# A change to a kernel

A Trainium2 kernel in raw Bass. Each change is traced through the code before it is run; then its result is given, and at the end why.

## The inputs

From the reference program:

~~~python
D_MODEL = 1024
BATCH = 1
SEQ = 256
DEPTH = 2
GRID_W = 64
CTX_LEN = 256
Q_BLOCK = 128
ROPE_BASE = 10000.0
EPS = 1e-6
MLA_HEADS = 8
MLA_NOPE = 64
MLA_ROPE = 32
MLA_QK = MLA_NOPE + MLA_ROPE
MLA_V = 64
MLA_Q_RANK = 384
MLA_KV_RANK = 256
GQA_HEADS = 8
GQA_KV_HEADS = 2
GQA_GROUP = GQA_HEADS // GQA_KV_HEADS
GQA_DIM = 64
FOUR_GROUPS = 4
FOUR_GROUP_DIM = 128
FOUR_WIDTH = FOUR_GROUPS * FOUR_GROUP_DIM
D_FF = 2816
CONV_W = 3
N_BRANCH = 3
KV_COLS = MLA_KV_RANK + MLA_ROPE + 2 * GQA_KV_HEADS * GQA_DIM
Q_COLS = MLA_Q_RANK + GQA_HEADS * GQA_DIM
FOUR_START = KV_COLS + Q_COLS
GATE_START = FOUR_START + FOUR_WIDTH
IN_COLS = GATE_START + N_BRANCH * D_MODEL
A_HEADS = 8
A_HEAD_DIM = 64
A_WIDTH = A_HEADS * A_HEAD_DIM
DILATED_PATTERNS = ((128, 1), (512, 4), (2048, 16))
A_HALF_STEPS = 64
A_BLOCK = 64
REL_BUCKETS = 32
REL_MAX_DISTANCE = 1024
B_HEADS = 4
B_KEY_DIM = 128
B_VAL_DIM = 256
B_K_WIDTH = B_HEADS * B_KEY_DIM
B_V_WIDTH = B_HEADS * B_VAL_DIM
CHUNK = 32
def setup_inputs(seed=0):
    out = dict(first_inputs(seed))
    for name, value in second_inputs(seed + 1).items():
        if name != "x":
            out[name + "_2"] = value
    return out
def setup_inputs(seed=0):
    import zlib
    import numpy as np
    out = dict(_drawn_inputs(seed))
    spreads = {}
    factors = {'ctx': 2.968,
     'b_mod': 3.808,
     'g_norm1': 8.0,
     'g_norm2': 6.056,
     'g_cq': 8.0,
     'g_ckv': 8.0,
     'g_qn_mla': 8.0,
     'g_kn_mla': 8.0,
     'g_qn_gqa': 8.0,
     'g_kn_gqa': 8.0,
     'conv_b': 8.0,
     'gla_gate_up_2': 2.674,
     'gla_gate_bias_2': 7.741,
     'gla_norm_2': 28.764,
     'hgrn_lower_bounds_2': 8.0,
     'hgrn_norm_2': 25.542,
     'rel_bias_2': 8.0}
    for name, (base, spread) in spreads.items():
        noise = np.random.default_rng([zlib.crc32(name.encode()), seed]).standard_normal(out[name].shape)
        drawn = base * np.exp(spread * noise) if base else spread * noise
        out[name] = __import__('jax').numpy.asarray(drawn.astype(out[name].dtype))
    for name, factor in factors.items():
        out[name] = (out[name] * factor).astype(out[name].dtype)
    return out
~~~

## The kernel

This version passes the check below. Parts that the changes do not touch are left out, as marked.

~~~python
from contextlib import ExitStack
import concourse.bass as bass
import numpy as np
from concourse import mybir
F32 = mybir.dt.float32
F32R = mybir.dt.float32r
U32 = mybir.dt.uint32
ALU = mybir.AluOpType
ACT = mybir.ActivationFunctionType
AX = mybir.AxisListType
P = 128
D = 1024
KD = D // P
SEQ = 256
DEPTH = 2
EPS = 1e-6
LN_EPS = 1e-5
HEADS = 8
NOPE, ROPE, MLA_QK, MLA_V = 64, 32, 96, 64
Q_RANK, KV_RANK = 384, 256
GQA_KV, GQA_DIM = 2, 64
# ... lines 22 to 37 left out
GATE_RANK = 16
MIX = A_WIDTH + B_HEADS * B_VAL
KM = MIX // P
AT_QA, AT_KA, AT_VA, AT_QB, AT_KB, AT_VB = 0, 512, 1024, 1536, 2048, 2560
AT_LR, AT_GATE_AB = 3584, 3616
C_HEADS, C_DIM = 12, 128
C_WIDTH = C_HEADS * C_DIM
GROUP = 2
C_GROUPS = C_HEADS // GROUP
CHUNK = 32
# ... lines 48 to 50 left out
BUCKETS = 32
MASKED = -1e30
RING = 2
PAIRS = 2
MERGE_ROWS = 18
SLOT = MERGE_ROWS * P
COLS = 256
CHUNK8 = KD * COLS
WIDE = 512
WIDE_ROWS = CHUNK8 // WIDE
DOWN_ROWS = (4, 4, 4, 4, 3, 3)
AFTER_DOWN = tuple(WIDE * k for k in DOWN_ROWS[1:] + (WIDE_ROWS,))
OUT_PARTS = 3
GEMM_BANKS = 4
SHEET_ROWS = [109, 88, 109, 88, 52, DEPTH * MOD_TILES, 2 * KD]
T_TAP0, T_TAP1, T_G1, T_G2, T_CKV, T_CQ = 0, 44, 88, 96, 104, 106
T_TAP2, T_CONVB = 0, 44
T_GATE_BIAS, T_GLA, T_HGRN, T_LB = 0, 8, 16, 28
C_SHEET = len(SHEET_ROWS) - 1
FIRST_MOD = 2 * D // COLS
# ... lines 71 to 76 left out
class Units:
    def __init__(self):
        self.turn, self.made, self.reads = 0, 0, [0] * GEMM_BANKS
# ... lines 80 to 85 left out
    def event(self):
        self.made += 1
        return self.made_now()
# ... lines 89 to 93 left out
    def enter(self, i, banks, events):
        per = [0] * GEMM_BANKS
        for j in range(banks):
            per[(self.turn + j) % GEMM_BANKS] += 1
        self.loop = (i, events, per, self.made, list(self.reads))
    def leave(self, times):
        _, events, per, made, reads = self.loop
        assert self.made - made == events and [a - b for a, b in zip(self.reads, reads)] == per
        self.made = made + times * events
        self.reads = [r + times * p for r, p in zip(reads, per)]
        self.loop = None
class Tally:
    def __init__(self, sem):
        self.sem, self.n, self.loop = sem, 0, None
    def next(self, by=1):
        self.n += by
        return self.now()
# ... lines 111 to 113 left out
    def enter(self, i, per):
        self.loop = (i, per, self.n)
    def leave(self, times):
        _, per, n = self.loop
        assert self.n - n == per, (self.n - n, per)
        self.n, self.loop = n + times * per, None
class Ring:
    def __init__(self, sems):
        self.n, self.landed = 0, [Tally(s) for s in sems]
    def next(self, loads=1):
        s = self.n % RING
        self.n += 1
        return s, self.landed[s].next(16 * loads)
    def enter(self, i, loads):
        per = [0] * RING
        for j, k in enumerate(loads):
            per[(self.n + j) % RING] += 16 * k
        [t.enter(i, p) for t, p in zip(self.landed, per)]
        self.body = len(loads)
    def leave(self, times):
        [t.leave(times) for t in self.landed]
        self.n += self.body * (times - 1)
def items_of(layer):
    return 4 if layer < DEPTH - 1 else 2
# ... lines 138 to 148 left out
def two_block_kernel(nc, a, out):
    ctx = ExitStack()
    with ctx:
        def sb(name, shape, dt=F32):
            return ctx.enter_context(nc.sbuf_tensor(name, shape, dt))
        def sem(name):
            return ctx.enter_context(nc.semaphore(name))
        pb = [ctx.enter_context(nc.psum_tensor(f"bank{i}", [P, 512], F32)) for i in range(8)]
# ... lines 157 to 161 left out
        cols = sb("cols", [P, len(SHEET_ROWS), max(SHEET_ROWS)])
# ... lines 163 to 166 left out
        eps = sb("eps", [P, 4])
        small = sb("small", [P, 96])
        lbv = sb("lbv", [P, 3, C_HEADS])
# ... lines 170 to 172 left out
        RAW, SPLIT, ACTS, X = (sum(SIZES[:i]) for i in range(4))
# ... lines 174 to 193 left out
        raw_w = view(RAW, RING, SLOT)
        w_co, w_fi = parts("weights", SPLIT, PAIRS, SLOT)
        hT = parts("normed", ACTS, KD, 512)
        squares = view(X, 4 * D)
        xn = view(X + 4096, 2, D)
        affine = view(X + 6144, 2, KD, P)
# ... lines 200 to 244 left out
        resets = view(ACTS + 7168, 512)
        ones = view(ACTS + 7680, P)
        tri = nc.alloc_sbuf_tensor_at("tri", [P, 2, P], U32, offset=arena_at + 4 * (ACTS + 7840))
        y2T = parts("mixed", X, KM, SEQ)
# ... lines 249 to 258 left out
        up_sb = shaped(rows(2 * GATE_RANK, X + 16384, 2 * 512), (2, 512))
# ... lines 260 to 271 left out
        first_loaded = sem("first_loaded")
        x_loaded, ctx_loaded, loaded = sem("x_loaded"), sem("ctx_loaded"), sem("loaded")
        landed = [sem(f"weights_landed{i}") for i in range(RING)]
        first_landed = [sem(f"first_landed{i}") for i in range(RING, FIRST_MOD)]
        coarse_ready, fine_ready = sem("coarse_ready"), sem("fine_ready")
        gemm_done = sem("gemm_done")
        bank_read = [sem(f"bank_read{i}") for i in range(GEMM_BANKS)]
        dve_done, act_done = sem("dve_done"), sem("act_done")
        banks_cleared = sem("banks_cleared")
        silu_ready, diff_ready, diff_saved = sem("silu_ready"), sem("diff_ready"), sem("diff_saved")
        mid_ready, mid_coarse = sem("mid_ready"), sem("mid_coarse")
        mod_ready, gates_saved, gates_loaded = sem("mod_ready"), sem("gates_saved"), sem("gates_loaded")
        x_done = sem("x_done")
        zeros_ready, gains_ready, tables_ready, gqa_ready = sem("zeros_ready"), sem("gains_ready"), sem("tables_ready"), sem("gqa_ready")
        roots_ready, xn_ready = sem("roots_ready"), sem("xn_ready")
        h_coarse, h_ready, act_coarse = sem("h_coarse"), sem("h_ready"), sem("act_coarse")
        h_half, h_even, odd_ready = sem("h_half"), sem("h_even"), sem("odd_ready")
        ukv_loaded, uq_loaded, dft_loaded = sem("ukv_loaded"), sem("uq_loaded"), sem("dft_loaded")
        raw_ready, sq_ready, ssh_ready = sem("raw_ready"), sem("sq_ready"), sem("ssh_ready")
        rsh_ready, nrm_ready = sem("rsh_ready"), sem("nrm_ready")
        scores_done, max_done, exp_done = sem("scores_done"), sem("max_done"), sem("exp_done")
        pT_done, pT_copied, biased = sem("pT_done"), sem("pT_copied"), sem("biased")
        conv_mid, silu_done, m_done = sem("conv_mid"), sem("silu_done"), sem("m_done")
        bias_loaded, up_cleared, up_loaded = sem("bias_loaded"), sem("up_cleared"), sem("up_loaded")
        tri_loaded, ln_loaded, ln_root = sem("tri_loaded"), sem("ln_loaded"), sem("ln_root")
        abs_ready, lng_ready, gate_ready = sem("abs_ready"), sem("lng_ready"), sem("gate_ready")
        d_ready, exps_ready = sem("d_ready"), sem("exps_ready")
        qe_ready, kd_ready, qd_ready = sem("qe_ready"), sem("kd_ready"), sem("qd_ready")
# ... lines 300 to 311 stand in the diff
        def _(pe):
            u = Units()
            ring = Ring(landed)
            fine = Tally(fine_ready)
            seen = {s: Tally(s) for s in (xn_ready, h_ready, h_even, nrm_ready, gqa_ready, exp_done, pT_copied, biased, m_done,
# ... lines 317 to 324 left out
            def split_weights(k, n, loads=1):
                ring.next(loads)
                p = fine.n % PAIRS
                pe.wait_ge(fine_ready, fine.next())
                slot_release.append(("fine", fine.n))
                return [w[:, p, 0:k * n].rearrange("p (k n) -> p k n", k=k) for w in (w_co, w_fi)]
# ... lines 331 to 335 left out
            def end(mm):
                mm.then_inc(gemm_done, 1)
                u.event()
# ... lines 339 to 373 left out
            def token_rows(o, acts, a0, t, w, k_rows, n, first, last):
                for k in range(k_rows):
                    mm = three(o, [v[:, a0 + k, t * P:(t + 1) * P] for v in acts], [v[:, k, 0:n] for v in w],
                               first and k == 0, last and k == k_rows - 1)
                return mm
# ... lines 379 to 381 left out
            def wide_product(acts, tiles, loads=1, last_row=None):
                accs = []
# ... lines 384 to 442 left out
            def norm(nt, project=False, started=0):
                for t in range(nt):
                    if t >= started:
                        xn_transposes(t)
                    if project and t == 1:
                        w = split_weights(KD, COLS)
                    if project and t >= 1:
                        seen_next(h_ready)
                        token_product(hT, t - 1, w, COLS)
                if project:
                    seen_next(h_ready)
                    token_product(hT, nt - 1, w, COLS)
# ... lines 455 to 488 left out
            def heads_prep(l):
# ... lines 490 to 504 left out
                following = products(*tiles[0])
                for s, (kind, t) in enumerate(tiles):
                    copied = following
                    if s + 1 < len(tiles):
                        following = products(*tiles[s + 1])
# ... lines 510 to 596 left out
            def merge(l):
# ... lines 598 to 606 left out
                with pe.Fori(0, KD // 2) as i:
                    enter_loop(i, 12, 14, [3, 4, 3, 4], True)
                    for _ in range(2):
# ... lines 610 to 612 left out
                        second = split_weights(MERGE_ROWS, P, 4)
# ... lines 614 to 628 left out
            def ffn_up(l):
# ... lines 630 to 633 left out
                def pair(head=False):
                    for first in range(2):
                        w = split_weights(KD, COLS)
                        if head and first == 0 and n > SEQ:
                            accs = [begin() for _ in range(2)]
# ... lines 639 to 659 left out
            def ffn_down(l):
                nt = items_of(l)
                made = seen[m_done].n
                parts_n = len(DOWN_ROWS)
                with pe.Fori(0, D // WIDE) as i:
                    enter_loop(i, nt, parts_n - 1 + nt, [1] * parts_n, True)
                    k0, accs = 0, []
# ... lines 667 to 760 left out
            def scan_out(V, v, banks, scored):
                evacuated(scored)
                units = GROUP * V // P
# ... lines 764 to 784 left out
            held = pb[4:6]
            def out_part(part, accs):
                w = split_weights(WIDE_ROWS, WIDE)
                for t in range(2):
                    mm = token_rows(accs[t][:, :], y2T, WIDE_ROWS * part, t, w, WIDE_ROWS, WIDE, part == 0, part == OUT_PARTS - 1)
                    if part == OUT_PARTS - 1:
# ... lines 791 to 796 stand in the diff
            for _ in range(4):
                features()
            for _ in range(2):
# ... lines 800 to 834 left out
            rest = [begin() for _ in range(2)]
            out_part(0, rest)
            scan_norm(B_VAL, norm_bufs[1])
            seen_next(y_ready)
# ... lines 839 to 846 stand in the diff
            tokens()
            for _ in range(3):
                features()
            for g in range(C_GROUPS):
# ... lines 851 to 860 left out
                if not more:
                    rest = [begin() for _ in range(2)]
# ... lines 863 to 867 left out
                if gates:
                    for _ in range(2):
                        features()
            seen_next(y_ready, 2)
# ... lines 872 to 879 stand in the diff
            ring = Ring(landed)
            coarse = Tally(coarse_ready)
            done = Tally(act_done)
            seen = {s: Tally(s) for s in (x_done, h_ready, h_even, raw_ready, ssh_ready, max_done, pT_done, mid_ready, lng_ready,
# ... lines 884 to 889 left out
            def take():
                b = u.bank()
                act.wait_ge(gemm_done, u.event())
                return b, pb[b]
            def skip(n=1):
                for _ in range(n):
                    u.bank()
                    u.event()
            def read(ins, b):
                ins.then_inc(bank_read[b], 1)
            def step(ins):
                ins.then_inc(act_done, 1)
                done.next()
            def settle():
                act.wait_ge(act_done, done.now())
# ... lines 905 to 908 left out
            def seen_next(s, by=1):
                act.wait_ge(s, seen[s].next(by))
# ... lines 911 to 913 left out
            def split(size, loads=1, ahead=0):
                s, v = ring.next(loads)
                act.wait_ge(landed[s], v)
                act.wait_ge(gemm_done, u.made_now() + ahead)
                p = coarse.n % PAIRS
                nc.scalar.copy(w_co[:, p, 0:size], raw_w[:, s, 0:size]).then_inc(coarse_ready, 1)
                coarse.next()
# ... lines 921 to 932 left out
            def sqrt_table():
                step(nc.scalar.activation(small[:, 94:95], eps[:, 0:1], ACT.Sqrt))
            def squares_of_x(tiles):
                for t in tiles:
                    step(nc.scalar.activation(squares[:, t * D:(t + 1) * D], x_tok[:, t, :], ACT.Square, accum_out=small[:, t:t + 1]))
# ... lines 938 to 951 stand in the diff
                    if t >= 2 and not second:
                        act.wait_ge(h_ready, before + t - 1)
                    elif t >= 2:
                        seen_next((h_even, h_ready)[t % 2])
                    b, ps = take()
                    for k in range(4):
                        m = nc.scalar.activation(affine[:, t % 2, k, :], ps[:, k * P:(k + 1) * P], ACT.Identity,
                                                 scale=mod_gain[:, l, second, k, t // 2:t // 2 + 1],
                                                 bias=mod_t[:, l, 3 * KD * second + k, t // 2:t // 2 + 1])
                        if k < 3:
                            step(m)
                    read(m, b)
# ... lines 964 to 969 stand in the diff
                        settle()
                        roots_of_x(t + 2, t + 3)
                    skip()
                    if t == l == second == 0:
                        skip(2)
                    if not second:
                        if t == nt - 1:
                            split(CHUNK8)
                        if t >= 1:
                            copy_out(proj[:, t - 1, 0:COLS], n=COLS)
                if not second:
                    copy_out(proj[:, nt - 1, 0:COLS], n=COLS)
                if second:
                    seen[h_even].next()
                    seen[h_ready].next()
                else:
                    seen[h_ready].next(nt)
# ... lines 987 to 1223 left out
            def ffn_down(l):
                nt = items_of(l)
                parts_n = len(DOWN_ROWS)
# ... lines 1227 to 1253 left out
            updates = 0
# ... lines 1255 to 1309 left out
            def scan_norm(banks, scale, bufs=norm_bufs[0]):
                osb, osq, _ = bufs
                seen_next(scan_read)
                if bufs is norm_bufs[0]:
                    act.wait_ge(y_ready, seen[y_ready].n)
# ... lines 1315 to 1325 left out
            def rest_taken():
                for _ in range(2):
                    u.bank()
                u.event()
            def out_tail(following):
                split(CHUNK8)
                u.event()
# ... lines 1333 to 1344 stand in the diff
            turn_x()
            split(CHUNK8)
            copy_out(lrT, 2 * GATE_RANK, SEQ)
            for dst in (qaT, kaT):
                for c in range(2):
                    features(ACT.Copy, lambda j: dst[:, 2 * c + j, :])
# ... lines 1351 to 1356 stand in the diff
                for d in range(2):
                    z = zt[:, d, :]
# ... lines 1359 to 1387 left out
            for grp in range(2):
# ... lines 1389 to 1397 left out
                if grp == 1:
                    scan_root(B_VAL)
                    split(CHUNK8)
                scan_norm(pb[6:8], 1.0, norm_bufs[grp])
# ... lines 1402 to 1409 stand in the diff
            def log_gates(g):
                for d in range(2):
# ... lines 1412 to 1462 left out
        def _(dve):
            u = Units()
            done = Tally(dve_done)
            coarse = Tally(coarse_ready)
            slots = [0]
            seen = {s: Tally(s) for s in (roots_ready, sq_ready, rsh_ready, scores_done, exp_done, silu_done, conv_mid,
                                          h_coarse, h_even, odd_ready, act_coarse, abs_ready, kd_ready, qd_ready)}
            n_x, n_max, n_bias = [0], [0], [0]
            def take():
                b = u.bank()
                dve.wait_ge(gemm_done, u.event())
                return b, pb[b]
            def skip(n=1):
                for _ in range(n):
                    u.bank()
                    u.event()
            def read(ins, b):
                ins.then_inc(bank_read[b], 1)
            def step(ins):
                ins.then_inc(dve_done, 1)
                done.next()
            def settle():
                dve.wait_ge(dve_done, done.now())
            def link(ins):
                step(ins)
                settle()
# ... lines 1489 to 1492 left out
            def seen_next(s, by=1):
                dve.wait_ge(s, seen[s].next(by))
# ... lines 1495 to 1501 stand in the diff
                nc.vector.tensor_tensor(w_fi[:, p, 0:size], raw_w[:, s, 0:size], w_co[:, p, 0:size].bitcast(F32),
                                        ALU.subtract).then_inc(fine_ready, 1)
# ... lines 1504 to 1512 left out
            def later():
                b = u.bank()
                return b, u.event(), u.reads_now(b)
            def made(unit):
                dve.wait_ge(gemm_done, unit[1])
# ... lines 1518 to 1527 left out
            def mod_units(last=False):
                units = [later()] if noted[0] > FIRST_MOD else []
                noted[0] += 1
                return units if last else units + [later()]
            def mod_chunk(units=None, last=False):
                units = units or mod_units(last)
# ... lines 1534 to 1545 left out
            def xn_of(t):
                nc.vector.tensor_scalar(xn[:, t % 2, :], x_tok[:, t, :], small[:, 8 + t:9 + t], None, ALU.mult).then_inc(xn_ready, 1)
            def norm_begin(t0, t1):
                seen_next(roots_ready)
# ... lines 1550 to 1555 stand in the diff
                    if t >= started:
                        norm_begin(t, t + 1)
                        xn_of(t)
# ... lines 1559 to 1569 stand in the diff
                    unit = later()
                b, ps = made(unit)
                reads = unit[2]
                used.append(unit[1])
                if second and t >= 2 and t % 2 == 0:
                    seen_next(h_even)
                if t >= 1 and not second:
                    skip()
                for k in range(4, 8):
                    m = nc.vector.tensor_scalar(affine[:, t % 2, k, :], ps[:, (k - 4) * P:(k - 3) * P],
                                                mod_gain[:, l, second, k, t // 2:t // 2 + 1],
                                                mod_t[:, l, 3 * KD * second + k, t // 2:t // 2 + 1], ALU.mult, ALU.add)
                    if k < 7:
                        step(m)
                read(m, b)
                dve.wait_ge(bank_read[b], reads)
                settle()
                at = slice(t * P, (t + 1) * P)
                if second and t % 2 == 0:
# ... lines 1589 to 1595 stand in the diff
            def project(l):
                for c in range(COLS, AT_TAIL, WIDE):
                    fine(CHUNK8)
                    u.event()
# ... lines 1600 to 1628 left out
            def latents(l):
                full = items_of(l)
                used = []
# ... lines 1632 to 1651 left out
            def heads_prep(l):
# ... lines 1653 to 1672 left out
                def rotate_mla(s):
                    kind, t = tiles[s]
                    part = raw[s % 2].rearrange("p (h d) -> p h d", h=HEADS)[:, :, NOPE:MLA_QK].rearrange("p h (f e) -> p h f e", f=2)
                    return rotate(lambda f: part[:, :, f, :], part, rope_mla[:, int(kind == "k"), 2 * t:2 * t + 2, :], HEADS, ROPE // 2)
                def rotate_gqa(s):
# ... lines 1678 to 1681 left out
                    half = GQA_DIM // 2
# ... lines 1683 to 1819 left out
            def add_to_x(use, t, c, s, b, ps, k):
                gates, pieces = gate_b[use], piece[use]
                read(nc.vector.tensor_tensor(pieces[:, k % 2, :], ps[:, 0:WIDE], gates[:, s, bass.ds(c, WIDE)], ALU.mult), b)
                dve.wait_ge(bank_read[b], u.reads_now(b))
                xs = x_tok[:, t, bass.ds(c, WIDE)]
                nc.vector.tensor_tensor(xs, xs, pieces[:, k % 2, :], ALU.add).then_inc(x_done, 1)
                n_x[0] += 1
            def mix_out(l):
# ... lines 1828 to 1836 stand in the diff
                        if c == D // WIDE - 1 and 1 <= t <= 2:
                            dve.wait_ge(x_done, n_x[0] - 1)
                            norm_begin(t - 1, t)
                            xn_of(t - 1)
            def ffn_up(l):
# ... lines 1842 to 1855 left out
                def pair(f):
# ... lines 1857 to 1860 left out
                    for j in range(2):
# ... lines 1862 to 1864 left out
                        nc.vector.tensor_tensor(mT[:, bass.ds(f + j, 1), 0:n], conv_a[:, j, 0:n], conv_v[:, j, 0:n],
                                                ALU.mult).then_inc(mid_ready, 1)
                pair(0)
                times = D_FF // COLS // 2
                with dve.Fori(0, times) as i:
# ... lines 1870 to 1877 left out
                    for c in counts:
                        c.leave(times)
                slots[0] += 4 * (times - 1)
# ... lines 1881 to 1901 stand in the diff
                step(nc.vector.memset(eps[:, j:j + 1], e))
            nc.vector.memset(small[:, 95:96], 0.0).then_inc(mid_ready, 1)
            nc.vector.memset(gain_cols[:, :, :], 1.0).then_inc(gains_ready, 1)
            skip()
# ... lines 1906 to 1922 left out
            nc.vector.memset(small[:, 95:96], 0.0).then_inc(diff_ready, 1)
# ... lines 1924 to 1930 left out
            first_unit = later()
            first_row(7)
            mod_out(later(), 0, 6, 2)
            settle()
            dve.wait_ge(bank_read[(u.turn - 1) % GEMM_BANKS], u.reads_now((u.turn - 1) % GEMM_BANKS))
# ... lines 1936 to 1942 stand in the diff
                    dve.wait_ge(diff_saved, 16)
                heads_prep(l)
                attend(l)
                if l == 0:
# ... lines 1947 to 1949 left out
                    for layer, second in ((0, 1), (1, 0)):
                        step(gains(layer, second))
                    gains(1, 1).then_inc(mod_ready, 1)
                fine(SLOT)
                fourier(l)
# ... lines 1955 to 1969 stand in the diff
                        fine_of(xT, 4 * half, 4, t * P, P)
            def chunk(following=CHUNK8, units=2):
                fine(following)
                skip(units)
            scans = [0]
            def decays(d, g):
# ... lines 1976 to 1982 left out
                ref, end = (CHUNK // 2 - 1, CHUNK - 1) if d == 0 else (CHUNK // 2, 0)
                shape = [P, GROUP * CHUNKS, CHUNK]
                nc.vector.tensor_tensor(lv, rv[:, :, end:end + 1].to_broadcast(shape), rv, ALU.subtract).then_inc(d_ready, 1)
                nc.vector.tensor_tensor(mv, rv, rv[:, :, ref:ref + 1].to_broadcast(shape), ALU.subtract).then_inc(d_ready, 1)
# ... lines 1987 to 1994 left out
                nc.vector.tensor_tensor(far[:, :, 0:8:7], far[:, :, 1:7:5], total[:, :, 1:7:5], ALU.add).then_inc(d_ready, 1)
            def factors(d, scan, q, k):
                run, mid, last, inv, span2, span3 = decay[d]
                dve.wait_ge(exps_ready, 5 * scan + 4)
                nc.vector.tensor_tensor(last, last, k, ALU.mult).then_inc(kd_ready, 1)
# ... lines 2000 to 2036 left out
            def scan_norm(V, f0, gain0, gates, bufs=norm_bufs[0]):
                osb, _, rsd = bufs
                nv = V // P
                units = GROUP * nv
# ... lines 2041 to 2050 left out
                split_here([v[:, f0:f0 + units, :] for v in y2T],
                           osb[:, 0:units * SEQ].rearrange("p (f t) -> p f t", f=units)).then_inc(y_ready, 1)
# ... lines 2053 to 2062 left out
            def out_tail(l, norm, rest, following):
                fine(CHUNK8)
                u.event()
                norm()
                u.event()
# ... lines 2068 to 2085 stand in the diff
                    dve.wait_ge(ln_root, 2 * l + t + 1)
                    for at in halves:
                        xs = x_tok[:, t, at]
                        step(nc.vector.scalar_tensor_tensor(out=xs, in0=xs, scalar=small[:, 72 + 2 * t:73 + 2 * t], in1=lnb[:, 0, at],
                                                            op0=ALU.subtract, op1=ALU.mult))
                    seen_next(roots_ready)
                    link(nc.vector.reciprocal(small[:, 82 + t:83 + t], small[:, 80 + t:81 + t]))
                    for at in halves:
                        xs = x_tok[:, t, at]
                        nc.vector.scalar_tensor_tensor(out=xs, in0=xs, scalar=small[:, 82 + t:83 + t], in1=lnb[:, 1, at],
# ... lines 2096 to 2101 stand in the diff
                for h in range(B_HEADS):
                    b, ps = take()
                    at = T_GATE_BIAS + d * B_HEADS + h
# ... lines 2105 to 2110 stand in the diff
                chunk()
                if ab_filled[0] == 3:
                    for d in range(2):
                        seen_next(abs_ready)
                        z = gate_ab[:, d, :, :]
                        nc.vector.scalar_tensor_tensor(out=z, in0=z, scalar=0.0, in1=zt[:, d, :].rearrange("p (h t) -> p h t", h=B_HEADS),
                                                       op0=ALU.min, op1=ALU.subtract).then_inc(lng_ready, 1)
                ab_filled[0] += 1
            def turned_out(i):
# ... lines 2120 to 2125 left out
                split_here([v[:, 0:4, at] for v in y2T], ya).then_inc(y_ready, 1)
# ... lines 2127 to 2148 left out
            for scan in range(4):
# ... lines 2150 to 2159 left out
                elif d == 0:
                    fine(CHUNK8)
                    u.event()
            norm_roots(roots())
            ab_norm(0)
            fine(CHUNK8)
# ... lines 2166 to 2175 stand in the diff
                evacuated()
                for d in range(2):
                    for h in range(GROUP):
# ... lines 2179 to 2182 left out
                    nc.vector.tensor_scalar(c[:, C_K + d, :], c[:, C_G + d, :], -1.0, 1.0, ALU.mult, ALU.add).then_inc(f_ready, 1)
# ... lines 2184 to 2203 left out
            for g in range(C_GROUPS):
# ... lines 2205 to 2219 left out
                else:
                    fine(CHUNK8)
                    u.event()
                    rest = rest_taken()
# ... lines 2224 to 2236 left out
        def _(pool):
# ... lines 2238 to 2261 left out
            load(rope_m[:, :, :, :], a["c_rope_m"].rearrange("(t p) (s n) -> p t s n", p=P, s=2))
            load(rope_g[:, :, :, :], a["c_rope_g"].rearrange("(t p) (s n) -> p t s n", p=P, s=2))
            for l in range(DEPTH):
# ... lines 2265 to 2270 stand in the diff
                    t = 2 * j
                    at = slice(t * P, (t + 1) * P)
                    pool.wait_ge(h_coarse, before + t + 1)
                    pool.wait_ge(h_half, made + j + 1)
                    nc.gpsimd.tensor_tensor(hT[1][:, :, at], affine[:, 0, :, :], hT[0][:, :, at].bitcast(F32),
                                            ALU.subtract).then_inc(h_even, 1)
            updates = 0
            heads = 0
            for l in range(DEPTH):
                if l:
                    pool.wait_ge(x_done, updates)
# ... lines 2282 to 2286 left out
                pool.wait_ge(gemm_done, projected[l])
# ... lines 2288 to 2290 left out
                for j, kind in enumerate(("q", "k")):
                    for table, rope, which, d in ((rope_mla, rope_m, 0, ROPE), (rope_gqa, rope_g, 1, GQA_DIM)):
# ... lines 2293 to 2295 left out
                        nc.gpsimd.tensor_tensor(table[:, j].rearrange("p a (f e) -> p a f e", f=2), turns, gain,
                                                ALU.mult).then_inc(tables_ready, 1)
                pool.wait_ge(gemm_done, latents_turned[l])
# ... lines 2299 to 2307 left out
                if l == 0:
                    pool.wait_ge(mod_ready, 2)
                    pool.dma_start(gate_dram.rearrange("c r n -> r c n"),
                                   gate_rows.rearrange("r (c n) -> r c n", c=2 * DEPTH)).then_inc(gates_saved, 16)
                    pool.wait_ge(gates_saved, 16)
                def gates(use):
                    for s in range(items_of(l) // 2):
                        src = bass.AP(gate_dram.tensor, (2 * l + use) * 2 * D + s * P, [[0, P], [2 * P, KD], [1, P]])
# ... lines 2316 to 2321 stand in the diff
                made = KF * l
                def mid(v, f):
                    return v[:, bass.ds(f, 1), 0:items_of(l) * P]
                def coarse(f):
                    nc.gpsimd.tensor_copy(mid(mT_parts[0], f), mid(mT, f)).then_inc(mid_coarse, 1)
                def fine(f):
                    nc.gpsimd.tensor_tensor(mid(mT_parts[1], f), mid(mT, f), mid(mT_parts[0], f).bitcast(F32),
                                            ALU.subtract).then_inc(m_done, 1)
                pool.wait_ge(mid_ready, made + 2)
                coarse(0)
                with pool.Fori(0, KF - 1) as i:
                    pool.wait_ge(mid_coarse, i + (made + 1))
                    pool.wait_ge(mid_ready, i + (made + 3))
                    coarse(i + 1)
                    fine(i)
# ... lines 2337 to 2342 stand in the diff
                src = bass.AP(diff_dram.tensor, t * P, [[1, P], [DIFFS, HEADS], [1, SEQ]])
                pool.wait_ge(diff_saved, 16)
                pool.dma_start(biasH[:, t, :, :], src).then_inc(bias_loaded, 16)
            pool.wait_ge(up_cleared, 1)
            for d in range(2):
                pool.dma_start(up_sb[d * GATE_RANK:(d + 1) * GATE_RANK, d, :], a["gla_gate_up_2"][0, d]).then_inc(up_loaded, 16)
            pool.dma_start(tri[:, :, :], a["c_tri"].rearrange("p (s n) -> p s n", s=2)).then_inc(tri_loaded, 16)
            def norm_rows(l):
# ... lines 2351 to 2356 stand in the diff
        def _(sp):
            n = [0]
            kinds = {"mm": gemm_done, "fine": fine_ready}
# ... lines 2360 to 2365 left out
            def fill(s, pieces):
                at = 0
                for src in pieces:
                    k, w = src.shape[1], src.shape[2]
                    sp.dma_start(raw_w[:, s, at:at + k * w].rearrange("p (k n) -> p k n", k=k), src).then_inc(landed[s], 16)
# ... lines 2371 to 2451 left out
def constants():
# ... lines 2453 to 2455 left out
    norm = 1.0 / np.sqrt(SEQ * P)
# ... lines 2457 to 2466 left out
    half, exact = BUCKETS // 2, BUCKETS // 4
# ... lines 2468 to 2480 left out
GATE_LOADS = []
# ... lines 2482 to 2484 left out
_INS = [
# ... lines 2486 to 2490 left out
def kernel(**inputs):
# ... lines 2492 to 2495 left out
    given = {name: np.ascontiguousarray(inputs[name]) for name in _INS}
# ... lines 2497 to 2503 left out
~~~

## The check

Each version is built for the chip and then run in the instruction-level simulator with its race detector on. The run must end, and the outputs must be finite and agree with the reference within bounds. A version can fail by a data race, a semaphore race, a deadlock, NaN or inf, wrong values, a read of memory that it has not written, or a refusal by the build. The simulator fills memory that was never written with NaN and refuses most reads of bytes that still belong to an earlier tile. The race detector takes semaphore waits and drains, with what follows from them, as order. Queue order serves between TensorE's matmuls and transposes, except in the row-tile case below; on another engine it does not order a compute instruction's write after an earlier compute instruction's read, whatever the distance. It also counts as data races, when nothing orders them, two engines on one PSUM bank and 32-partition quadrant, reads included; two matmuls from different row tiles of one tiling mode into one bank and quadrant; and two Pool instructions in which different Q7 cores both read or both write the same 16 partitions, the cores being counted from each operand's start partition. A wait on an engine's compute instruction covers its earlier compute instructions. Most reads of SBUF or PSUM bytes last written under another tensor's name are refused, padding included.

## Change 1, to the kernel above

~~~diff
--- before.py
+++ after.py
@@ -300,12 +300,13 @@
         span2_ready, span3_ready, crossed = sem("span2_ready"), sem("span3_ready"), sem("crossed")
         scan_read, o_sq, y_ready = sem("scan_read"), sem("o_sq"), sem("y_ready")
         f_ready, lb_ready, lb_diff = sem("f_ready"), sem("lb_ready"), sem("lb_diff")
-        out_saved = sem("out_saved")
+        out_saved, pool_piece = sem("out_saved"), sem("pool_piece")
         def kview(w):
             return w.rearrange("(k p) n -> p k n", p=P)
         def row_bcast(ap, off, n, parts=P):
             return bass.AP(ap.tensor, off, [[0, parts], [1, n]])
         slot_release = []
+        pool_fines = []
         projected, latents_turned = [], []
         block = ctx.enter_context(nc.Block())
         @block.tensor
@@ -791,6 +792,12 @@
                         end(mm)
                 if part < OUT_PARTS - 1:
                     end(mm)
+            def out_last(rest):
+                part = OUT_PARTS - 1
+                w = [split_weights(WIDE_ROWS, WIDE) for _ in range(2)]
+                for t in range(2):
+                    for half, accs in enumerate((held, rest)):
+                        end(token_rows(accs[t][:, :], y2T, WIDE_ROWS * part, t, w[half], WIDE_ROWS, WIDE, False, True))
             turn_x(lambda t, half: X_UPDATES - 1 + t)
             w = split_weights(KD, P)
             feature_product(w, KD, 0, xT, SEQ)
@@ -839,8 +846,7 @@
             out_part(1, held)
             out_part(1, rest)
             seen_next(y_ready)
-            out_part(2, held)
-            out_part(2, rest)
+            out_last(rest)
             turn_x(lambda t, half: X_UPDATES + 2 * t + half + 1)
             for _ in range(3):
                 features()
@@ -872,8 +878,7 @@
             out_part(1, held)
             out_part(1, rest)
             seen_next(y_ready, 2)
-            out_part(2, held)
-            out_part(2, rest)
+            out_last(rest)
         @block.scalar
         def _(act):
             u = Units()
@@ -938,14 +943,16 @@
             def roots_of_x(t0, t1):
                 nc.scalar.activation(small[:, 4 + t0:4 + t1], small[:, t0:t1], ACT.Sqrt, scale=1.0 / D,
                                      bias=eps[:, 0:1]).then_inc(roots_ready, 1)
+            def row_root(t, updates):
+                act.wait_ge(x_done, updates + t + 1)
+                squares_of_x([t])
+                settle()
+                roots_of_x(t, t + 1)
             def norm(l, second, nt, updates):
                 if updates:
                     sqrt_table()
-                    for t in range(nt):
-                        act.wait_ge(x_done, updates - nt + t + 1)
-                        squares_of_x([t])
-                        settle()
-                        roots_of_x(t, t + 1)
+                    for t in range(min(nt, 3)):
+                        row_root(t, updates - nt)
                 act.wait_ge(mod_ready, 1 if l == second == 0 else 2)
                 before = seen[h_ready].n
                 for t in range(nt):
@@ -964,6 +971,8 @@
                     act.wait_ge(bank_read[b], u.reads_now(b))
                     settle()
                     nc.scalar.copy(hT[0][:, 0:4, t * P:(t + 1) * P], affine[:, t % 2, 0:4, :]).then_inc(h_coarse, 1)
+                    if updates and t == 0 and nt > 3:
+                        row_root(3, updates - nt)
                     if l == second == 0 and t < 2:
                         act.wait_ge(ctx_loaded, 16)
                         squares_of_x([t + 2])
@@ -1333,12 +1342,11 @@
                 split(CHUNK8)
                 u.event()
                 split(CHUNK8)
-                for _ in range(2):
-                    u.event()
-                if following:
-                    split(following)
                 for t in range(2):
-                    u.event()
+                    for half in range(2):
+                        u.event()
+                        if t and half == 0 and following:
+                            split(following)
                     seen_next(ln_root)
                     nc.scalar.activation(small[:, 80 + t:81 + t], small[:, 73 + 2 * t:74 + 2 * t], ACT.Sqrt,
                                          bias=eps[:, 3:4]).then_inc(roots_ready, 1)
@@ -1351,6 +1359,8 @@
             for c in range(2):
                 tokens(va[:, :, c * COLS:(c + 1) * COLS])
             skip(2 * B_HEADS)
+            act.wait_ge(lb_diff, 1)
+            nc.scalar.activation(lbv[:, 1, :], lbv[:, 0, :], ACT.Sigmoid).then_inc(lb_ready, 1)
             for d in range(2):
                 features(ACT.Silu, lambda j: sgT[:, 2 * d + j, :])
             def log_gate_step(c):
@@ -1402,8 +1412,7 @@
             rest_taken()
             scan_root(B_VAL, norm_bufs[1])
             out_tail(CHUNK8)
-            act.wait_ge(lb_diff, 1)
-            nc.scalar.activation(lbv[:, 1, :], lbv[:, 0, :], ACT.Sigmoid).then_inc(lb_ready, 1)
+            step(nc.scalar.activation(small[:, 94:95], eps[:, 0:1], ACT.Sigmoid))
             turn_x()
             def input_half(g, which):
                 return lambda j: c_in[g % 2][:, which, j * SEQ:(j + 1) * SEQ]
@@ -1495,7 +1504,15 @@
             def copy_out(dst, m=P, n=512):
                 b, ps = take()
                 read(nc.vector.tensor_copy(dst, ps[0:m, 0:n]), b)
+            given = [0]
+            def fine_elsewhere(size):
+                pool_fines.append((slots[0] % RING, coarse.n % PAIRS, size, coarse.n + 1))
+                slots[0] += 1
+                given[0] = coarse.next()
             def fine(size):
+                if given[0]:
+                    dve.wait_ge(fine_ready, given[0])
+                    given[0] = 0
                 s, p = slots[0] % RING, coarse.n % PAIRS
                 slots[0] += 1
                 dve.wait_ge(coarse_ready, coarse.next())
@@ -1550,6 +1567,21 @@
                 link(nc.vector.reciprocal(small[:, 8 + t0:8 + t1], small[:, 4 + t0:4 + t1]))
             def norm(l, second, nt, first=None, started=0):
                 used = []
+                if second:
+                    units = []
+                    for t in range(nt):
+                        skip()
+                        units.append(later())
+                    for t in range(nt):
+                        new = t + nt // 2
+                        if new < nt:
+                            if new >= 2:
+                                dve.wait_ge(gemm_done, units[new - 2][1])
+                            norm_begin(new, new + 1)
+                            xn_of(new)
+                        norm_out(l, t, second, used, units[t])
+                    seen[h_even].next()
+                    return
                 for t in range(nt):
                     if t >= 2:
                         dve.wait_ge(gemm_done, used[t - 2])
@@ -1559,11 +1591,8 @@
                     if t >= 1:
                         norm_out(l, t - 1, second, used, first if t == 1 else None)
                 norm_out(l, nt - 1, second, used)
-                if second:
-                    seen[h_even].next()
-                else:
-                    fine(CHUNK8)
-                    skip()
+                fine(CHUNK8)
+                skip()
             def norm_out(l, t, second, used, unit=None):
                 if unit is None:
                     skip()
@@ -1589,7 +1618,10 @@
                     nc.vector.tensor_copy(hT[0][:, 4:8, at], affine[:, t % 2, 4:8, :]).then_inc(h_half, 1)
                     seen[h_coarse].next()
                     return
-                link(nc.vector.tensor_copy(hT[0][:, 4:8, at], affine[:, t % 2, 4:8, :]))
+                if second:
+                    link(nc.vector.tensor_tensor(hT[0][:, 4:8, at], affine[:, t % 2, 4:8, :], affine[:, t % 2, 4:8, :], ALU.max))
+                else:
+                    link(nc.vector.tensor_copy(hT[0][:, 4:8, at], affine[:, t % 2, 4:8, :]))
                 seen_next(h_coarse)
                 nc.vector.tensor_tensor(hT[1][:, :, at], affine[:, t % 2, :, :], hT[0][:, :, at].bitcast(F32),
                                         ALU.subtract).then_inc(h_ready, 1)
@@ -1828,9 +1860,11 @@
                 for c in range(D // WIDE):
                     fine(CHUNK8)
                     u.event()
-                    fine(CHUNK8)
                     if c == 0:
+                        fine(CHUNK8)
                         dve.wait_ge(gates_loaded, 16 * GATE_LOADS[2 * l])
+                    else:
+                        fine_elsewhere(CHUNK8)
                     for t in range(items_of(l)):
                         b, ps = take()
                         add_to_x(0, t, c * WIDE, t // 2, b, ps, t)
@@ -1881,21 +1915,25 @@
             def ffn_down(l):
                 nt = items_of(l)
                 parts_n = len(DOWN_ROWS)
-                with dve.Fori(0, D // WIDE) as i:
-                    u.enter(i, nt, parts_n - 1 + nt)
-                    coarse.enter(i, parts_n)
+                turn = u.turn
+                for c in range(D // WIDE):
+                    u.turn = turn
                     for part in range(parts_n):
-                        fine(AFTER_DOWN[part])
+                        if c == D // WIDE - 1 and part == parts_n - 1:
+                            fine_elsewhere(AFTER_DOWN[part])
+                        else:
+                            fine(AFTER_DOWN[part])
                         if part < parts_n - 1:
                             u.event()
-                    dve.wait_ge(gates_loaded, 16 * GATE_LOADS[2 * l + 1])
+                    if c == 0:
+                        dve.wait_ge(gates_loaded, 16 * GATE_LOADS[2 * l + 1])
                     for t in range(nt):
                         b, ps = take()
-                        add_to_x(1, t, i * WIDE, t // 2, b, ps, t)
-                    for c in (u, coarse):
-                        c.leave(D // WIDE)
-                n_x[0] += (D // WIDE - 1) * nt
-                slots[0] += parts_n * (D // WIDE - 1)
+                        add_to_x(1, t, c * WIDE, t // 2, b, ps, t)
+                        if c == D // WIDE - 1 and l < DEPTH - 1 and 1 <= t <= 2:
+                            dve.wait_ge(x_done, n_x[0] - 1)
+                            norm_begin(t - 1, t)
+                            xn_of(t - 1)
             for b in range(GEMM_BANKS):
                 nc.vector.memset(pb[b][:, 0:COLS], 0.0).then_inc(banks_cleared, 1)
             for j, e in enumerate((EPS, MLA_QK * EPS, GQA_DIM * EPS, LN_EPS)):
@@ -1936,7 +1974,7 @@
             gains(0, 0).then_inc(mod_ready, 1)
             dve.wait_ge(mod_ready, 1)
             for l in range(DEPTH):
-                norm(l, 0, 4, None if l else first_unit, 0 if l else 2)
+                norm(l, 0, 4, None if l else first_unit, 2)
                 project(l)
                 latents(l)
                 if l == 0:
@@ -1955,15 +1993,11 @@
                 merge(l)
                 mix_out(l)
                 dve.wait_ge(x_done, n_x[0])
-                norm(l, 1, items_of(l), started=items_of(l) // 2)
+                norm(l, 1, items_of(l))
                 ffn_up(l)
                 ffn_down(l)
                 dve.wait_ge(x_done, n_x[0])
             assert n_x[0] == X_UPDATES
-            nc.vector.memset(up_sb, 0.0).then_inc(up_cleared, 1)
-            step(nc.vector.memset(ones, 1.0))
-            link(nc.vector.memset(resets, 1.0))
-            step(nc.vector.memset(resets.rearrange("p (c t) -> p c t", t=CHUNK)[:, :, 0:1], 0.0))
             def turn_x():
                 for t in range(2):
                     for half in range(2):
@@ -2068,18 +2102,17 @@
                 fine(CHUNK8)
                 fine(CHUNK8)
                 dve.wait_ge(ln_loaded, 32 * (l + 1))
+                if following:
+                    fine_elsewhere(following)
                 for t in range(2):
                     dve.wait_ge(gemm_done, u.event())
                     link(out_rows(t, 0, pb[4 + t]))
                     out_stats(t, 0)
-                for t in range(2):
                     dve.wait_ge(gemm_done, u.event())
                     b = rest[t]
                     read(out_rows(t, 1, pb[b]), b)
                     dve.wait_ge(bank_read[b], u.reads_now(b))
                     out_stats(t, 1)
-                    if t and following:
-                        fine(following)
                     settle()
                     nc.vector.bn_aggr(small[:, 72 + 2 * t:74 + 2 * t], small[:, 16 + 12 * t:28 + 12 * t]).then_inc(ln_root, 1)
                     halves = [slice(c * WIDE, (c + 1) * WIDE) for c in range(D // WIDE)]
@@ -2096,6 +2129,12 @@
                                                        op0=ALU.mult, op1=ALU.add).then_inc(x_done, 1)
             turn_x()
             chunk(units=1)
+            nc.vector.memset(up_sb, 0.0).then_inc(up_cleared, 1)
+            step(nc.vector.memset(ones, 1.0))
+            link(nc.vector.memset(resets, 1.0))
+            step(nc.vector.memset(resets.rearrange("p (c t) -> p c t", t=CHUNK)[:, :, 0:1], 0.0))
+            nc.vector.tensor_tensor(lbv[:, 0, :], cols[:, 4, T_LB + C_HEADS:T_LB + 2 * C_HEADS], cols[:, 4, T_LB:T_LB + C_HEADS],
+                                    ALU.subtract).then_inc(lb_diff, 1)
             for _ in range(6):
                 chunk()
             for d in range(2):
@@ -2105,6 +2144,8 @@
                     read(nc.vector.tensor_scalar(gate_ab[:, d, h, :], ps[:, 0:SEQ], cols[:, 4, at:at + 1], None, ALU.add), b)
             for _ in range(2):
                 chunk()
+            dve.wait_ge(lb_ready, 1)
+            link(nc.vector.tensor_scalar(lbv[:, 2, :], lbv[:, 1, :], -1.0, 1.0, ALU.mult, ALU.add))
             dve.wait_ge(bias_loaded, 32)
             ab_filled = [0]
             def ab_fill():
@@ -2166,10 +2207,6 @@
             rest = rest_taken()
             norm_roots(roots(), norm_bufs[1])
             out_tail(0, lambda: ab_norm(1), rest, CHUNK8)
-            nc.vector.tensor_tensor(lbv[:, 0, :], cols[:, 4, T_LB + C_HEADS:T_LB + 2 * C_HEADS], cols[:, 4, T_LB:T_LB + C_HEADS],
-                                    ALU.subtract).then_inc(lb_diff, 1)
-            dve.wait_ge(lb_ready, 1)
-            link(nc.vector.tensor_scalar(lbv[:, 2, :], lbv[:, 1, :], -1.0, 1.0, ALU.mult, ALU.add))
             turn_x()
             def forget(g):
                 c = c_in[g % 2]
@@ -2265,6 +2302,23 @@
                 for at, name, n in ((0, "g_qn_mla", 96), (96, "g_kn_mla", 96), (192, "g_qn_gqa", 64), (256, "g_kn_gqa", 64)):
                     load(g_rows[:, l, at:at + n], row_bcast(a[name], l * n, n))
             assert loads[0] == OTHER_LOADS, loads
+            given = iter(pool_fines)
+            pieces = [0]
+            def weight_fine():
+                s, p, size, n = next(given)
+                pool.wait_ge(coarse_ready, n)
+                pool.wait_ge(fine_ready, n - 1)
+                quarter = size // 4
+                for j in range(4):
+                    at = slice(j * quarter, (j + 1) * quarter)
+                    if j == 3:
+                        pool.wait_ge(pool_piece, pieces[0])
+                    m = nc.gpsimd.tensor_tensor(w_fi[:, p, at], raw_w[:, s, at], w_co[:, p, at].bitcast(F32), ALU.subtract)
+                    if j < 3:
+                        m.then_inc(pool_piece, 1)
+                        pieces[0] += 1
+                    else:
+                        m.then_inc(fine_ready, 1)
             def even_fine(l):
                 before, made = 4 + 8 * l, 2 * l
                 for j in range(items_of(l) // 2):
@@ -2316,6 +2370,7 @@
                         pool.dma_start(gate_b[use][:, s, :].rearrange("p (k n) -> p k n", k=KD), src).then_inc(gates_loaded, 16)
                 pool.wait_ge(y_ready, KD * (l + 1))
                 gates(0)
+                weight_fine()
                 updates += D // WIDE * items_of(l)
                 pool.wait_ge(x_done, updates)
                 even_fine(l)
@@ -2337,6 +2392,7 @@
                 pool.wait_ge(mid_coarse, made + KF)
                 fine(KF - 1)
                 gates(1)
+                weight_fine()
                 updates += D // WIDE * items_of(l)
             pool.wait_ge(x_done, updates)
             for t in range(2):
@@ -2351,6 +2407,7 @@
                 pool.dma_start(lnb[:, 0, :], row_bcast(a["ln_gain_2"], l * D, D)).then_inc(ln_loaded, 16)
                 pool.dma_start(lnb[:, 1, :], row_bcast(a["ln_bias_2"], l * D, D)).then_inc(ln_loaded, 16)
             norm_rows(0)
+            weight_fine()
             pool.wait_ge(x_done, updates + 4)
             norm_rows(1)
         @block.sync
~~~

### Trace

1. Hunks in order.
- Semaphore `pool_piece` and trace-time list `pool_fines`.
- PE `out_last`: both last weight chunks taken first, rows ordered held0, rest0, held1, rest1; used twice.
- ACT `row_root`; row 3's root moves behind row 0's `h_coarse`.
- ACT `out_tail`: `split(following)` moves behind the third event.
- ACT Sigmoid into `lbv[:, 1]` moves earlier; a dummy Sigmoid writes `small[:, 94:95]`.
- DVE `fine_elsewhere`, and a wait in `fine`.
- DVE `norm` gets a branch for `second`; odd rows use `max(x, x)`.
- `mix_out` hands one chunk to Pool; `ffn_down` is unrolled, hands one over and starts the next norm.
- `up_sb`, `ones`, `resets` and `lbv` setup move.
- DVE `out_tail` reordered.
- Pool `weight_fine`, called in five places.

2. Do Pool's calls match the list? DVE appends at `mix_out` c=1 (l=0), `ffn_down` c=1 part 5 (l=0), the same two for l=1, then `out_tail` with CHUNK8: five. The call with `following` None appends nothing. Pool calls after `gates(0)` and `gates(1)` per layer and after `norm_rows(0)`: five, same order. The vector block is traced before the Pool block, so the iterator is full. Sizes: `AFTER_DOWN[5]` is 512 * 4 = 2048, quarter 512, inside a 2304 slot.

3. Can `fine_ready` be met by different increments? For chunk n, Pool waits `coarse_ready` n and `fine_ready` n-1; DVE's next `fine` does `dve.wait_ge(fine_ready, given[0])` with n. DVE n-1, Pool n, DVE n+1 are therefore a chain. Quarters 0 to 2 raise `pool_piece` by 3; quarter 3 waits 3, 6, ... 15, so `fine_ready` n implies all quarters. No alternative increment exists.

4. Are Pool's bytes ordered? `raw_w` is landed before ACT's copy, whose `coarse_ready` n Pool awaits. ACT waited `gemm_done` for the pair's last user before that copy, so `w_fi[:, p]` is free as well. SP refills on "fine" and PE reads after `fine_ready` n. All operands are SBUF from partition 0, so each Q7 core keeps its own partitions. The Trainium skill's GPSIMD page says consecutive Pool instructions are no barrier between cores; no quarter reads what another wrote, so none is needed.

5. Could Pool's position deadlock? At `mix_out` Pool waits `y_ready`, issues gates, then needs coarse n and fine n-1, neither needing `even_fine`. After `gates(1)` nothing else is asked of Pool until x updates finish. In the tail, `weight_fine` stands before `x_done >= updates + 4`, and DVE's LN work does not wait for the handed chunk. No cycle in the printed lines.

6. Unrolled `ffn_down`, nt=4: each c has 5 part events plus 4 token events; `u.turn = turn` repeats the loop's banks. For nt=2, both trips use banks turn and turn+1, as PE's `Fori` does with `enter_loop`. Six chunks per trip are even, so slot and pair parity agree. Piece slot 0 is rewritten after the next multiply's `bank_read` wait, which covers the earlier add.

7. The early norm in `ffn_down`, l=0, c=1. At t=1 row 1 is added, then `x_done >= n_x - 1` covers row 0; `norm_begin(0, 1)` needs ACT's first root, which needs only row 0. At t=2 row 1 likewise. PE already holds four accumulators, so it goes on. DVE then calls `norm` with `started` 2, and roots 2 and 3 follow in order. No wait closes a circle.

8. Does `xn` at X+4096 overwrite something PE still reads in the last rows? The placement of `mT_parts` is left out. PE's event count, `parts_n - 1 + nt`, makes five parts finish before the token ends, so when row 0 is done only k rows 19 to 21 remain. ACT already wrote `squares` at X after row 0's `x_done` in the passing version. If a part starts at X with 512 words per row, `xn` covers rows 8 to 11, already consumed. The printed lines show no conflict; some exposure remains.

9. New `norm` for `second`, nt=4. `units` are built as skip, later, four times, the same order PE makes them; the reads for a repeated bank are 1 then 2 above the base.
- t=0: new=2 waits `units[0]`, freeing xn slot 0; row 2's root is among the first three.
- t=1: new=3 waits `units[1]`; root 3 comes after ACT's `h_coarse` of row 0, which needs only PE.
- t=2: new=4 is skipped and `h_even` is awaited before affine slot 0 is rewritten.
- t=3: slot 1 was read by row 1's subtract; row 2's settles cover it, and ACT waits `h_ready`.
- nt=2: `mix_out` made row 0, t=0 makes row 1 in an untouched slot, and `h_even` is counted once.

10. `max(affine, affine)` into `hT[0]`: two SBUF inputs starting in the same quadrant, value unchanged, output of the same dtype as the copy's, then `link`. Legal, and the subtract still leaves the remainder.

11. `out_last` against its consumers. DVE takes event held(t), then rest(t): PE's order. ACT's three splits precede them; the second reuses part 1 held's pair after its event, the third part 1 rest's after its event, so PE can take both chunks before any final matmul. `split(following)` reuses the held pair, last read by held1, the third event, which is exactly `made_now()` there. While DVE reads bank 4, PE writes rest or bank 5: no shared bank.

12. Does DVE's LN order stay sound? `link(out_rows(t, 0, ...))` precedes its stats; the `bank_read` wait precedes `out_stats(t, 1)`; `settle()` precedes `bn_aggr`.

13. `lbv`: DVE raises `lb_diff` after its first chunk; ACT waits for it after the eight skipped units, and DVE waits `lb_ready` only after the gate units and two chunks. ACT's sigmoid needs nothing later from DVE. Sheet 4, columns 28 to 51, is within its 52 rows and the same sheet feeds the gate bias.

14. Moved memsets: `up_cleared` still precedes Pool's `up_loaded` DMAs, and DVE reaches it without needing PE's gate units. `resets` ends at ACTS+7680, `ones` at +7808, `tri` begins at +7840. The region was free since `x_done`, and in the old order DVE's part of xT's writing came after them, so those bytes cannot be that part's. The dummy Sigmoid writes column 94, as `sqrt_table` does, with settles between.

15. Weighing: counts, pair reuse, bank turns and waits agree everywhere printed. The riskiest access is DVE's `xn` write during `ffn_down`; the `gemm_done` wait in `take()`, with five parts already finished, orders it under the likely layout. The forecast is a pass, with a data race there as the main alternative.

Verdict before the run: it passes the check (chance of passing: 82 in 100).

### Result

The version passed the check. It also gave the right result on a Trainium2 chip.

## Why change 1 passed

A near version failed with a data race:

~~~text
PsumBankConflict: PSUM bank conflict (core 0): DVE READ(bank0) and the earlier PE WRITE(bank0) both use PSUM bank 0, partitions 0-31, and nothing orders them: the earlier instruction is PE instruction #7482 and engine DVE is only synchronized with PE instructions through #7474.
Prior Instruction I-5608 :  PE Matmult out=[dt.float32@bank0_set+384:[[512, 128], [1, 128]]] in=[dt.float32@ident_set:[[128, 128], [1, 128]], dt.float32@x_tok_set+896:[[4096, 128], [1, 128]]] start_tensor_calc=True stop_tensor_calc=True is_transpose=True tile_size=(128, 128) tile_position=(0, 0)  update:S[gemm_done]++1
[cut]
~~~

From that version to this one:

~~~diff
--- before.py
+++ after.py
@@ -1916,5 +1916,7 @@
                 nt = items_of(l)
                 parts_n = len(DOWN_ROWS)
+                turn = u.turn
                 for c in range(D // WIDE):
+                    u.turn = turn
                     for part in range(parts_n):
                         if c == D // WIDE - 1 and part == parts_n - 1:
~~~

The unrolled `ffn_down` on the vector engine could most easily have lost bank agreement with PE. PE still runs `with pe.Fori(0, D // WIDE) as i:`. Its body is traced once, so both trips use the same `nt` banks, and PE's turn advances by `nt` once. DVE now takes banks in a Python loop, so each `u.bank()` would advance further in trip 1. `turn = u.turn` and `u.turn = turn` set the turn back for every trip.

With `nt` 4 (layer 0) the reset changes nothing, since four banks modulo `GEMM_BANKS` return to the start. With `nt` 2 (layer 1) its absence makes DVE's trip 1 use turn+2 and turn+3 where PE fills turn and turn+1. DVE then stays two banks ahead of PE.

The near version lacks exactly these two lines. Its event counts stay right, since they do not depend on the bank. Its message has DVE reading bank0 while synchronized with PE only through #7474, against PE's later transpose of `x_tok`, #7482. Input `x_tok_set+896` is the last transpose of row 0's second half, and the eight instructions after #7474 fit the first two units of the first `turn_x` after the layers, which PE puts in turn+2 and turn+3. That `turn_x` waits only for `X_UPDATES - 1 + t`, so it can start once row 0 is added. The read is then likely still `ffn_down`'s own: row 1 of trip 1 in layer 1, taken from turn+3 after a wait for row 1's matmuls, which PE wrote to turn+1.

The rule is the check's, repeated in the message: two engines on one PSUM bank and quadrant need an order. The PSUM page of the Trainium skill gives the same rule.

The trace in hindsight. The forecast was right. Step 6 decided it: "For nt=2, both trips use banks turn and turn+1, as PE's `Fori` does" is the property the near version lacks. Its counts hold: 5 + 4 events for `nt` 4, and six chunks per trip.

Step 1 is false in "called in five places": there are three call lines, executed five times, as step 2 counts.

Step 2's call with `following` None is not printed. Step 8 rested on a guessed layout ("If a part starts at X"), and step 14's "with settles between" on left-out lines. The pass shows no race at these places in the simulator. Step 15 named the `xn` write as riskiest, while the near failure was a bank turn.

To carry over. When one engine's loop is unrolled in Python while its partner keeps a hardware loop traced once, check that each unrolled trip restarts the bank rotation, especially where the banks used per trip (here 2) do not fill the rotation (here 4).
